# A change to a kernel

A Trainium2 kernel in Tile. Each change is traced through the code before it is run; then its result is given, and at the end why.

## The inputs

From the reference program:

~~~python
D_MODEL = 1024
BATCH = 1
SEQ = 1024
DEPTH = 2
GRID_W = 64
CTX_LEN = 256
N_MIXERS = 2
EPS = 1e-6
CHUNK = 128
A_WIDTH = 2 * D_MODEL
A_GROUPS = 8
A_GROUP_DIM = A_WIDTH // A_GROUPS
HEAD_DIM = 64
N_HEADS = D_MODEL // HEAD_DIM
N_KV_HEADS = 4
Q_PER_KV = N_HEADS // N_KV_HEADS
WINDOW = 128
BLOCK = 128
ROPE_THETA = 10000.0
N_FREQ = HEAD_DIM // 4
QKV_DIM = (N_HEADS + 2 * N_KV_HEADS) * HEAD_DIM
FFN_DIM = 2816
CONV_W = 3
N_LAYERS_A = (DEPTH + 1) // 2
N_LAYERS_B = DEPTH // 2
kernel_name = "hybrid_gmlp_swa_convglu_dit"
_drawn_inputs = setup_inputs
def setup_inputs(seed: int = 0) -> dict:
    key = jax.random.key(seed)
    ks = jax.random.split(key, 24)
    n = lambda k, shape: jax.random.normal(k, shape, jnp.float32)
    D, E, F = D_MODEL, A_WIDTH, FFN_DIM
    return {
        "x": n(ks[0], (BATCH, SEQ, D)),
        "c": n(ks[1], (BATCH, D)),
        "ctx": n(ks[2], (BATCH, CTX_LEN, D)),
        "c_ctx": n(ks[3], (D,)),
        "ada_w": n(ks[4], (DEPTH, D, 6 * D)) * (0.5 * D ** -0.5),
        "ada_b": n(ks[5], (DEPTH, 6 * D)) * 0.01,
        "norm_g": 1.0 + 0.05 * n(ks[6], (DEPTH, 4, D)),
        "a_w_in": n(ks[7], (N_LAYERS_A, D, 2 * E)) * D ** -0.5,
        "a_ln_g": 1.0 + 0.05 * n(ks[8], (N_LAYERS_A, E)),
        "a_ln_b": 0.02 * n(ks[9], (N_LAYERS_A, E)),
        "a_w_s": n(ks[10], (N_LAYERS_A, A_GROUPS, CHUNK, CHUNK)) * CHUNK ** -0.5,
        "a_b_s": 1.0 + 0.05 * n(ks[11], (N_LAYERS_A, A_GROUPS, CHUNK)),
        "a_w_out": n(ks[12], (N_LAYERS_A, E, D)) * E ** -0.5,
        "b_w_qkv": n(ks[13], (N_LAYERS_B, D, QKV_DIM)) * D ** -0.5,
        "b_b_qkv": 0.02 * n(ks[14], (N_LAYERS_B, QKV_DIM)),
        "b_sink": n(ks[15], (N_LAYERS_B, N_HEADS)),
        "b_w_o": n(ks[16], (N_LAYERS_B, N_HEADS * HEAD_DIM, D)) * (N_HEADS * HEAD_DIM) ** -0.5,
        "f_w_up": n(ks[17], (DEPTH, D, 2 * F)) * D ** -0.5,
        "f_conv_w": n(ks[18], (DEPTH, CONV_W, F)) * CONV_W ** -0.5,
        "f_conv_b": 0.02 * n(ks[19], (DEPTH, F)),
        "f_w_down": n(ks[20], (DEPTH, F, D)) * F ** -0.5,
    }
def setup_inputs(seed=0):
    import zlib
    import numpy as np
    out = dict(_drawn_inputs(seed))
    spreads = {}
    factors = {'a_ln_g': 5.141, 'a_ln_b': 8.0, 'a_b_s': 5.321, 'b_sink': 8.0, 'f_conv_b': 7.998}
    for name, (base, spread) in spreads.items():
        noise = np.random.default_rng([zlib.crc32(name.encode()), seed]).standard_normal(out[name].shape)
        drawn = base * np.exp(spread * noise) if base else spread * noise
        out[name] = __import__('jax').numpy.asarray(drawn.astype(out[name].dtype))
    for name, factor in factors.items():
        out[name] = (out[name] * factor).astype(out[name].dtype)
    return out
~~~

## The kernel

This version passes the check below. Parts that the changes do not touch are left out, as marked.

~~~python
from contextlib import ExitStack
import numpy as np
import concourse.bass as bass
import concourse.tile as tile
from concourse import mybir
from concourse.masks import make_identity
from concourse._compat import with_exitstack
F32 = mybir.dt.float32
F32R = mybir.dt.float32r
AF = mybir.ActivationFunctionType
ALU = mybir.AluOpType
P = 128
D = 1024
KD = D // P
# ... lines 15 to 19 left out
EPS = 1e-6
# ... lines 21 to 31 left out
):
    nc = tc.nc
    pins = set()
    class Engine:
        def __init__(self, eng, name):
            self.eng, self.name = eng, name
        def __getattr__(self, op):
            fn = getattr(self.eng, op)
# ... lines 40 to 45 left out
    V, S, G, T = Engine(nc.vector, "V"), Engine(nc.scalar, "S"), Engine(nc.gpsimd, "G"), Engine(nc.tensor, "T")
    Q = Engine(nc.sync, "Q")
    const = ctx.enter_context(tc.tile_pool(name="const", bufs=1))
    sb = ctx.enter_context(tc.tile_pool(name="sb", bufs=1))
    stage_pool = {}
    def open_pool(name, **leads):
# ... lines 52 to 54 left out
        stage_pool["guard"] = tc.tile_pool(name=name, bufs=1, reuse_waits="tile")
# ... lines 56 to 60 left out
    def nm(s):
        uid[0] += 1
        return f"{s}_{uid[0]}"
# ... lines 64 to 66 left out
    def sb_lead(tag):
        n = leads.pop(tag, 0)
        if n:
            G.memset(sb.tile([P, n], F32, name=nm("lead"), tag="lead" + tag, bufs=1), 0.0)
# ... lines 71 to 74 left out
    def lead(tag):
        n = stage_pool["leads"].pop(tag, 0)
        if n:
            G.memset(stage_pool["pool"].tile([P, n], F32, name=nm("lead"), tag="lead" + tag, bufs=1), 0.0)
    def t_tmp(shape=(P, 640), dt=F32):
        return stage_pool["pool"].tile(list(shape), dt, name=nm("tmp"), tag="tmp", bufs=8)
    def t_big(shape, dt=F32R):
        lead("big")
        return stage_pool["pool"].tile(list(shape), dt, name=nm("big"), tag="big", bufs=8)
# ... lines 84 to 89 left out
    def t_acc():
        return stage_pool["pool"].tile([P, 1024], F32, name=nm("acc"), tag="acc", bufs=2)
# ... lines 92 to 136 left out
    G.memset(ones_f, 1.0)
# ... lines 138 to 140 left out
    G.memset(mhalf, -0.5)
    mone = const.tile([P, 2], F32, name="mone")
    G.memset(mone, -1.0)
# ... lines 144 to 148 left out
    slots = {}
    def mod_cols(l, m, s):
        if (l, m) not in slots:
            slots[(l, m)] = len(slots)
        return modc[:, slots[(l, m)], s, :]
    def finish_cols(l, m, s, p, ks):
        dst = mod_cols(l, m, s)[:, ks]
        V.tensor_tensor(out=dst, in0=p, in1=abcols[:, 48 * l + 8 * m:48 * l + 8 * m + 8][:, ks], op=ALU.add)
        if m in (1, 4):
            o = 32 * l + (0 if m == 1 else 16)
            V.scalar_tensor_tensor(out=dst, in0=dst, scalar=1.0, in1=ngcols[:, o:o + 8][:, ks],
                                   op0=ALU.add, op1=ALU.mult)
    def ada_sums(l, m, streams, accs, space=None):
        for k in range(KD):
            raw = (space or t_raw)()
            Q.dma_start(raw, ada_w[l, k * P:(k + 1) * P, m * D:(m + 1) * D])
            for s, acc in zip(streams, accs):
                cc = ccols[:, 8 * s + k:8 * s + k + 1]
                if k == 0:
                    ins = V.tensor_scalar(out=acc, in0=raw, scalar1=cc, scalar2=None, op0=ALU.mult)
                else:
                    ins = V.scalar_tensor_tensor(out=acc, in0=raw, scalar=cc, in1=acc, op0=ALU.mult, op1=ALU.add)
                if space:
                    tc.keep_in_program_order(ins)
            yield
    def ada_gate(l, m, streams, accs, own):
        bb, ng = t_row(), t_row()
        Q.dma_start(bb, ada_b[l, m * D:(m + 1) * D].partition_broadcast(P))
        Q.dma_start(ng, norm_g[l, 1 if m == 2 else 3].partition_broadcast(P))
        for s, acc in zip(streams, accs):
            g = acc if own else t_gate()
            hi, lo = (t_row(F32R), t_row(F32R)) if own else (t_w("wh"), t_w("wl"))
            S.copy(hi, acc)
            V.tensor_sub(lo, acc, hi)
            if own or l == 1:
                yield
            for h in range(2):
                hs = slice(h * 512, (h + 1) * 512)
                p = (psA if own else psB)((P, 512))
                T.matmul(p, ones_r, hi[:, hs], start=True, stop=False)
                T.matmul(p, ones_r, lo[:, hs], start=False, stop=True)
                V.tensor_tensor(out=g[:, hs], in0=p, in1=bb[:, hs], op=ALU.add)
            V.tensor_tensor(out=g, in0=g, in1=ng, op=ALU.mult)
            gates[(l, m, s)] = g
# ... lines 193 to 199 stand in the diff
        acc = t_row()
        Q.dma_start(acc, gsum)
        bb, ng = t_row(), t_row()
        Q.dma_start(bb[0:1, :], ada_b[l:l + 1, m * D:(m + 1) * D])
        Q.dma_start(ng[0:1, :], norm_g[l, 1:2])
        hi, lo = t_row(F32R), t_row(F32R)
        S.copy(hi, acc)
        V.tensor_sub(lo, acc, hi)
        yield
        p = psA()
        for h in range(2):
            hs = slice(h * 512, (h + 1) * 512)
            T.matmul(p[:, h, :], ones_r, hi[:, hs], start=True, stop=False)
            T.matmul(p[:, h, :], ones_r, lo[:, hs], start=False, stop=True)
            V.tensor_tensor(out=acc[0:1, hs], in0=p[0:1, h, :], in1=bb[0:1, hs], op=ALU.add)
        V.tensor_tensor(out=acc[0:1, :], in0=acc[0:1, :], in1=ng[0:1, :], op=ALU.mult)
        Q.dma_start(grow, acc[0:1, :])
        yield
    def gate_back(l, m):
        g = t_gate()
        Q.dma_start(g, grow[0].partition_broadcast(P))
        gates[(l, m, 0)] = g
        yield
    def ada_cols(l, m, streams, accs, wide=False):
        for s, acc in zip(streams, accs):
            if (l, m) == (0, 0):
                p = psB()
                for k in range(KD):
                    T.matmul(p[:, k:k + 1], acc[:, k * P:(k + 1) * P], ones[:, 0:1], start=True, stop=True)
                finish_cols(l, m, s, p[:, 0:KD], slice(0, KD))
                continue
            tot = t_sm(KD)
            pw = psA((P, KD, P)) if wide else None
            for q in range(2):
                p = pw[:, 4 * q:4 * q + 4, :] if wide else psB((P, 4, P))
                for k in range(4):
                    kk = 4 * q + k
                    T.transpose(out=p[:, k, :], in_=acc[:, kk * P:(kk + 1) * P], identity=ident)
                V.tensor_reduce(out=tot[:, 4 * q:4 * q + 4], in_=p, op=ALU.add, axis=mybir.AxisListType.X)
            finish_cols(l, m, s, tot, slice(0, KD))
            if wide:
                yield
        yield
    def ada_steps(l, m, streams, own=False):
        accs = [(t_gate if own else t_acc)() for _ in streams]
        yield from ada_sums(l, m, streams, accs)
        yield from (ada_gate(l, m, streams, accs, own) if m in (2, 5) else ada_cols(l, m, streams, accs))
    gates = {}
    def chain(*gens):
        for g in gens:
            yield from g
    def woven(*gens):
        gens = list(gens)
        while gens:
            gens = [g for g in gens if next(g, 1) is None]
            yield
    def step(gen, n=1):
        for _ in range(n):
            next(gen, None)
    xs = [None] + [dr.tile([10 * P, D], F32, name=f"xs{i}") for i in range(1, 4)]
    xT = [dr.tile([P, KD, 10 * P], F32, name=f"xT{i}") for i in range(4)]
    vscr = [dr.tile([5 * P, E], F32, name=f"vscr{i}") for i in range(2)]
    qscr = dr.tile([SEQ, 2 * D], F32, name="qscr")
    qraw = dr.tile([3, P, 512], F32, name="qraw")
    oscr = dr.tile([P, KD, 2, SEQ], F32, name="oscr")
    actd = dr.tile([NF, P, SEQ + CTX], F32, name="actd")
    woscr = dr.tile([2, KD, P, 2, 512], F32, name="woscr")
    gsum = dr.tile([P, D], F32, name="gsum")
    grow = dr.tile([1, D], F32, name="grow")
    actc = dr.tile([4, NF // 2, P, 512], F32, name="actc")
    def src_row(stage, t):
        if stage == 0:
# ... lines 272 to 278 stand in the diff
            junk = spare.bitcast(mybir.dt.bfloat16)[:, 0:1024]
        r = rstT[:, nrst[0]:nrst[0] + 1]
# ... lines 281 to 292 stand in the diff
        pq = [pw[:, 4 * q:4 * q + 4, :] if wide else psB((P, 4, P)) for q in range(2)]
        for k in range(KD):
            T.transpose(out=pq[k // 4][:, k % 4, :], in_=xn[:, k * P:(k + 1) * P], identity=ident)
        for k in range(KD if mod else 0):
            gg, sh = (mod_cols(mod[0], m, 0 if t < 8 else 1)[:, k:k + 1] for m in (mod[1] + 1, mod[1]))
            if k % 2:
                V.tensor_scalar(out=xt[:, k, :], in0=pq[k // 4][:, k % 4, :], scalar1=gg, scalar2=sh,
                                op0=ALU.mult, op1=ALU.add)
            else:
                S.activation(xt[:, k, :], pq[k // 4][:, k % 4, :], AF.Identity, bias=sh, scale=gg)
        for q in range(0 if mod else 2):
            S.copy(xt[:, 4 * q:4 * q + 4, :], pq[q])
        S.dma_start(xT[stage][:, :, t * P:(t + 1) * P], xt)
        return xt
    def hk(hb, z, k):
        if (z, k // 2) not in hb:
            hb[z, k // 2] = t_big((P, 2, 640))
        return hb[z, k // 2][:, k % 2, :]
    def build(hb, stage, l, mi, segs, zeros, W, on_act=()):
        tms = {}
        def load(k):
            tms[k] = t_tmp()
            for a, b in zeros:
                G.memset(tms[k][:, a:b], 0.0)
            for col, tok, n in segs:
                Q.dma_start(tms[k][:, col:col + n], xT[stage][:, k, tok:tok + n])
        load(0)
        load(1)
        yield
        for k in range(KD):
            if k + 2 < KD:
                load(k + 2)
            tm = tms.pop(k)
            for col, tok, n in segs:
                s = 0 if tok < SEQ else 1
                gg, sh = mod_cols(l, mi + 1, s)[:, k:k + 1], mod_cols(l, mi, s)[:, k:k + 1]
                if k in on_act:
                    S.activation(tm[:, col:col + n], tm[:, col:col + n], AF.Identity, bias=sh, scale=gg)
                else:
                    V.tensor_scalar(out=tm[:, col:col + n], in0=tm[:, col:col + n], scalar1=gg, scalar2=sh,
                                    op0=ALU.mult, op1=ALU.add)
            S.copy(hk(hb, 0, k)[:, 0:W], tm[:, 0:W])
            V.tensor_sub(hk(hb, 1, k)[:, 0:W], tm[:, 0:W], hk(hb, 0, k)[:, 0:W])
            yield
    def up_cols(p, w, hb, c0, hw, halves=(0, 1)):
        wh, wl = w
        for k in range(KD):
            for i, (a, z) in enumerate(((wh, 0), (wh, 1), (wl, 0))):
                b = hk(hb, z, k)
                for h in halves:
                    T.matmul(p[:, h, :hw], a[:, k, :], b[:, c0 + h * hw:c0 + (h + 1) * hw],
                             start=(k == 0 and i == 0), stop=(k == KD - 1 and i == 2))
    def wo_steps():
        for k in range(KD):
            raw = t_raw()
            Q.dma_start(raw, w_o[0, k * P:(k + 1) * P, :])
            hi, lo = t_row(F32R), t_row(F32R)
            S.copy(hi, raw)
            V.tensor_sub(lo, raw, hi)
            for z, (w, eng) in enumerate(((hi, S), (lo, G))):
                eng.dma_start(woscr[:, k, :, z, :].rearrange("h p n -> p h n"),
                              w.bitcast(F32).rearrange("p (h n) -> p h n", h=2))
            yield
    active, mode = [], {"wide": False, "late": False}
    def tick():
        for gen in list(active):
            if next(gen, 1):
                active.remove(gen)
    def flushes(wide=False):
        while active:
            mode["wide"] = wide
            tick()
            mode["wide"] = False
            yield
    def opened(n):
        for _ in range(n):
            yield
        mode["late"] = True
    def gated(p, gate, y, part, junk):
# ... lines 372 to 378 stand in the diff
        Q.dma_start(xr, src_row(stage, t))
        y = t_row()
        ss = EPS
        for h in range(2):
            hs = slice(h * 512, (h + 1) * 512)
            ss = gated(banks[h], gate[:, hs], y[:, hs], ss, y.bitcast(mybir.dt.bfloat16)[:, 1024 * h:1024 * h + 512])
        yield 0
        r = t_sm(1)
        G.tensor_tensor(out=r, in0=ss, in1=mhalf, op=ALU.pow)
        V.scalar_tensor_tensor(out=xr, in0=y, scalar=r, in1=xr, op0=ALU.mult, op1=ALU.add)
        yield 0
        normed(xr, y, y)
        S.dma_start(xs[stage + 1][t * P:(t + 1) * P, :], xr)
        for _ in range(1 + rest):
            yield 0
        while mod and not mode["late"]:
            yield 0
        xt = flip(stage + 1, t, y, mode["wide"], mod)
        on_flip(t, xt)
    def post_norm(stage, t, y, gate, on_flip=None, spare=None, mod=None, own=False):
        xr = t_row()
        Q.dma_start(xr, src_row(stage, t))
        r = rstd_of(y, t_row() if own else None)
        yield 0
        z = t_row() if spare and not own else y
        scaled = V.scalar_tensor_tensor(out=z, in0=y, scalar=r, in1=gate, op0=ALU.mult, op1=ALU.mult)
        y = z
        if stage != 2:
            tc.keep_in_program_order(scaled)
        V.tensor_tensor(out=xr, in0=xr, in1=y, op=ALU.add)
# ... lines 409 to 416 stand in the diff
    def lazy_y():
        box = []
        def y():
            if not box:
                box.append(t_y())
            return box[0]
        return y
    def down_group(w, f0, nf, acts, joff, y, first, order, last=None, build=iter(()), mids=(), own={}):
        units = {}
        def get(h, u):
            if (h, u) not in units:
                n = min(2, nf - 2 * u)
                units[(h, u)] = w_rows(w, (f0 + 2 * u) * P, h * 512)
            return units[(h, u)]
        part = {}
        def mms(h, i, fs):
            if (h, i) not in part:
                part[(h, i)] = psB()
            j = joff[i]
            for f in fs:
                wh, wl = get(h, f // 2)
                ah, al = acts[f // 2]
                mm3(part[(h, i)], ah[:, f % 2, j:j + P], al[:, f % 2, j:j + P], wh[:, f % 2, :], wl[:, f % 2, :],
                    f == 0, f == nf - 1)
        def one(h, i, f0=0):
            mms(h, i, range(f0, nf))
            p = part.pop((h, i))
            hs = slice(h * 512, (h + 1) * 512)
            yv = y()[:, i, hs]
            if first:
                S.copy(yv, p)
            else:
                V.tensor_tensor(out=own[i][:, hs] if i in own else yv, in0=p, in1=yv, op=ALU.add)
        lead = {i: nf - 2 for i in order[:3]} if last is not None else {}
        step(build)
        if mids:
            mids[0]()
            for i in lead:
                mms(0, i, range(2))
            mids[1]()
            for i in lead:
                mms(0, i, range(2, lead[i]))
        else:
            for i in lead:
                mms(0, i, range(lead[i]))
        seq = [(h, i) for h in range(2) for i in order]
        if own:
            seq = [(0, i) for i in order[:3]] + [(1, i) for i in order] + [(0, i) for i in order[3:]]
        for n, (h, i) in enumerate(seq):
            if n and h < seq[n - 1][0]:
                units.clear()
            one(h, i, lead.get(i, 0) if h == 0 else 0)
            step(build)
            if last is not None:
                last(i, i not in [j for _, j in seq[n + 1:]])
    def finisher(stage, tiles, y, gate, order, on_flip=None, mod=None, own={}):
        def last(i, whole):
            t = tiles[i]
            if mod:
                for pn in held:
                    next(pn, None)
            elif whole:
                tick()
            if not whole:
                return
            pn = post_norm(stage, t, own.get(i, y()[:, i, :]), gate(t), on_flip, mod is not None, mod, i in own)
            next(pn)
            if not mod:
# ... lines 485 to 491 stand in the diff
        held = []
        return last
    LAT, MIX = [0, 1, 2, 3, 4], [5, 6, 7, 8, 9]
    hb0 = {}
    xn0 = t_y()
    pins.update("VSTQ")
    pA0 = psA()
    pl0 = [psB() for _ in range(4)] + [pA0[:, 0, :]]
    class AdaBlock:
        def __init__(self, k0, nk):
            self.k0, self.nk = k0, nk
            wd = nk * P
            kc = 4 // nk
            self.rvs = []
            for kq in range(KD // kc):
                rv = t_act((P, kc, 2, wd), F32)
                for s in range(2):
                    Q.dma_start(
                        rv[:, :, s, :],
                        ada_w[0, kq * kc * P:(kq + 1) * kc * P, s * D + k0 * P:s * D + k0 * P + wd]
                        .rearrange("(k p) n -> p k n", p=P))
                self.rvs += [rv[:, k] for k in range(kc)]
            self.av = t_acc()[:, 0:2 * wd].rearrange("p (s n) -> p s n", s=2)
        def accum(self, ks):
            for k in ks:
                cc = ccols[:, k:k + 1]
                if k == 0:
                    V.tensor_scalar(out=self.av, in0=self.rvs[k], scalar1=cc, scalar2=None, op0=ALU.mult)
                else:
                    V.scalar_tensor_tensor(out=self.av, in0=self.rvs[k], scalar=cc, in1=self.av,
                                           op0=ALU.mult, op1=ALU.add)
        def total(self):
            k0, nk = self.k0, self.nk
            p = pts[k0][:, 1, 256:256 + 2 * nk]
            for s in range(2):
                for n in range(nk):
                    T.matmul(p[:, s * nk + n:s * nk + n + 1], self.av[:, s, n * P:(n + 1) * P], ones[:, 0:1],
                             start=True, stop=True)
        def finish(self):
            k0, nk = self.k0, self.nk
            p = pts[k0][:, 1, 256:256 + 2 * nk]
            for s in (1, 0):
                finish_cols(0, s, 0, p[:, s * nk:(s + 1) * nk], slice(k0, k0 + nk))
    raws, w0, pts, tms = {}, {}, {}, {}
# ... lines 536 to 562 left out
    def head_mm(k, part):
        wh, wl = w0[0, k // 2]
        a, b = ((0, 0), (0, 1), (1, 0))[part]
        for i in range(5):
            T.matmul(pl0[i], hk(hb0, b, k)[:, i * P:(i + 1) * P], (wh, wl)[a][:, k % 2, :],
                     start=(k == 0 and part == 0), stop=(k == KD - 1 and part == 2))
# ... lines 569 to 584 left out
    for i, t in enumerate(LAT):
        r = rstd_of(xn0[:, i, :])
        V.tensor_scalar(out=xn0[:, i, :], in0=xn0[:, i, :], scalar1=r, scalar2=None, op0=ALU.mult)
# ... lines 588 to 690 left out
    wsc = [t_row(F32R, (P, 4, 2, P)) for _ in range(2)]
    Bs = [t_row(shape=(P, 8, P)) for _ in range(2)]
    def prep_ws():
# ... lines 694 to 711 left out
        for f in range(16):
            V.scalar_tensor_tensor(out=Bs[f // 8][:, f % 8, :], in0=p[:, f // 2, :],
                                   scalar=cols["lnb"][:, f:f + 1], in1=bb[:, f // 2 * P:(f // 2 + 1) * P],
                                   op0=ALU.mult, op1=ALU.add)
        yield
    def gmlp(si, hb, tiles, gate, extra, between, pre_last, on_flip=None, head=None, order=(0, 1, 2, 3, 4), mod=None):
# ... lines 718 to 722 left out
        for nb in range(4):
            if nb or not head:
                pA = psA()
                pl = [psB() for _ in range(4)] + [pA[:, 0, :]]
# ... lines 727 to 751 left out
        G.tensor_scalar(out=rs, in0=mv[:, :, 1], scalar1=EPS, scalar2=None, op0=ALU.add)
        G.tensor_tensor(out=rs, in0=rs, in1=mhalf.to_broadcast([P, 5]), op=ALU.pow)
        V.scalar_tensor_tensor(out=nmr, in0=mv[:, :, 0], scalar=-1.0, in1=rs, op0=ALU.mult, op1=ALU.mult)
# ... lines 755 to 757 left out
        def v_load(f):
            vs = t_row(shape=(P, 5, P))
            Q.dma_start(vs, vscr[si][:, f * P:(f + 1) * P].rearrange("(i p) c -> p i c", p=P))
            for i in range(5):
                G.tensor_scalar(out=vs[:, i, :], in0=vs[:, i, :], scalar1=rs[:, i:i + 1],
                                scalar2=nmr[:, i:i + 1], op0=ALU.mult, op1=ALU.add)
# ... lines 764 to 776 left out
        def s_part(f, wide=False):
# ... lines 778 to 784 left out
            else:
                pq = [psB((P, 2, 2 * P)) for _ in range(3)]
# ... lines 787 to 793 left out
            for z in (1, 0):
                for q in range(3):
                    n = min(2, 5 - 2 * q)
                    sq = s[:, 2 * q:2 * q + n, :]
                    V.scalar_tensor_tensor(out=sq, in0=pq[q][:, 0:n, z * P:(z + 1) * P], scalar=lg,
                                           in1=Bf.unsqueeze(1).to_broadcast([P, n, P]) if z else sq,
                                           op0=ALU.mult, op1=ALU.add)
            sf = s.rearrange("p a b -> p (a b)")
            V.tensor_tensor(out=sf, in0=sf, in1=uf, op=ALU.mult)
# ... lines 803 to 829 left out
        own = {order[-1]: t_row()} if mod else {}
        group(3, finisher(0, tiles, y, gate, order, on_flip, mod, own), pre_last(),
              (lambda: s_part(14, True), lambda: s_part(15, True)), own)
    COMBOS = ("a11", "s2", "s1", "s3", "a12", "a22", "s4")
    def split_into(dst, src):
        S.copy(dst[0], src)
        V.tensor_sub(dst[1], src, dst[0])
# ... lines 837 to 842 left out
    def weights(l, f, out, plain, loaded=None):
        wa, wb = loaded or raw_pair(l, f)
        def pair(*parts):
            hi, lo = t_w("wh"), t_w("wl")
            o = 0
            for src, names in parts:
                n = src.shape[-1]
                split_into((hi[:, o:o + n], lo[:, o:o + n]), src)
# ... lines 851 to 863 left out
        G.tensor_tensor(out=t1, in0=b12, in1=b11, op=ALU.subtract)
        G.tensor_tensor(out=t3, in0=b22, in1=b12, op=ALU.subtract)
# ... lines 866 to 876 left out
    def lat_ffn(l, stage, n0, halos, gate, between, steady, ctx=None, after=None):
# ... lines 878 to 911 left out
        def put(n, c, g, src):
            split_into([one_group(n, c, z, g) for z in range(2)], src)
        def lead_half(g):
            for c in range(2):
                r = t_row(shape=(P, 2, 2, 256))
                for q in range(2):
                    Q.dma_start(r[:, q], xT[stage][:, 4 * q + 2 * c:4 * q + 2 * c + 2, g * 512:g * 512 + 256])
# ... lines 919 to 923 left out
        def combine(g, led=False):
            tts = {}
            def load(c):
                tts[c] = [t_row(shape=(P, 2, 512)) for _ in range(2)]
                for q in range(2):
                    Q.dma_start(tts[c][q], xT[stage][:, 4 * q + 2 * c:4 * q + 2 * c + 2, g * 512:(g + 1) * 512])
# ... lines 930 to 934 left out
            for c in range(2):
                tt = tts.pop(c)
                (a11, a21), (a12, a22) = [(t[:, :, 0:256], t[:, :, 256:512]) for t in tt]
                uw = [t_row(shape=(P, 2, 2, 256)) for _ in range(2)]
# ... lines 939 to 979 left out
        def conv_gate(f, a, N, b, where):
            c = t_row()[:, 0:N]
            S.activation(c, a[:, 1:1 + N], AF.Identity, bias=cb[:, f:f + 1], scale=cw[:, NF + f:NF + f + 1])
            V.scalar_tensor_tensor(out=c, in0=a[:, 0:N], scalar=cw[:, f:f + 1], in1=c, op0=ALU.mult, op1=ALU.add)
            V.scalar_tensor_tensor(out=c, in0=a[:, 2:2 + N], scalar=cw[:, 2 * NF + f:2 * NF + f + 1], in1=c,
                                   op0=ALU.mult, op1=ALU.add)
            def rest():
                S.activation(c, c, AF.Gelu_apprx_tanh)
                cv = c.rearrange("p (h n) -> p h n", n=256) if len(b.shape) == 3 else c
                V.tensor_tensor(out=cv, in0=cv, in1=b, op=ALU.mult)
# ... lines 990 to 1012 left out
        def lead_in():
# ... lines 1014 to 1018 left out
            def halves(src):
                hl = [t_w("w" + z) for z in "hl"]
                split_into(hl, src)
# ... lines 1022 to 1049 left out
        def up_ctx(f, nxt, fill):
            W, more = next_weights(nxt)
            banks = [psB() for _ in range(2)]
            for bank, names in zip(banks, (("b11", "b21"), ("b12", "b22"))):
# ... lines 1054 to 1058 left out
                if bank is banks[0]:
                    a = t_edged(1028)
                    for e in (0, 1 + CTX):
                        G.memset(a[:, e:e + 1], 0.0)
# ... lines 1063 to 1067 left out
        def up_plain(f, nxt, fill):
# ... lines 1069 to 1071 left out
            for pair_, half in ((("b11", "b21"), X), (("b12", "b22"), Y)):
                for q in range(2):
                    for k in range(4):
# ... lines 1075 to 1079 left out
                        for out, src in ((half[:, 0:256 + lead], first), ((X2 if half is X else Y2)[:, 0:256], second)):
                            st, sp = q == 0 and k == 0, q == 1 and k == 3
                            xh, xl = (t[:, kk, :] for t in src)
# ... lines 1083 to 1087 left out
                if half is X:
                    a = t_edged(1028)
                    G.memset(a[:, 0:1], 0.0)
# ... lines 1091 to 1093 left out
                    G.tensor_copy(keep[:, f:f + 1], a[:, 512:513])
            step(more, 9)
            conv_gate(f, a, 512, pY[:, :, 0:256], 0)
        def up(f, groups, nxt):
# ... lines 1098 to 1137 left out
            if groups[0] == 0:
                G.memset(a[:, 0:1], 0.0)
            else:
                G.tensor_copy(a[:, 0:1], keep[:, f:f + 1])
            G.memset(a[:, 1 + N:2 + N], 0.0)
# ... lines 1143 to 1162 left out
        else:
            for _ in combine(0):
# ... lines 1165 to 1190 left out
        left = down_blocks(l, stage, gate, pairs, pair_sums(len(pairs) - 1, *pairs[-1]), early, ctx is not None)
        if ctx is not None:
            ctx_down(l, stage, gate, after, pairs, *left)
    def down_blocks(l, stage, gate, pairs, rest, early, inner):
# ... lines 1195 to 1204 left out
        first = [(a_tile("h"), a_tile("l")) for _ in range(3)]
# ... lines 1206 to 1210 left out
        def w_part(dst, g, second, h):
            for j, m in enumerate(members[g]):
                f = pairs[m][second]
                Q.dma_start(dst[:, j * 512:(j + 1) * 512], w_down[l][f * P:(f + 1) * P, h * 512:(h + 1) * 512])
# ... lines 1215 to 1220 left out
        def fetch(p, g):
# ... lines 1222 to 1240 left out
            if p == "p1":
                src = r1[g]
            elif p == "p6":
                V.tensor_sub(r1[g][:, 0:n], r12[g][:, 0:n], r1[g][:, 0:n])
                src = t_row()
                V.tensor_sub(src[:, 0:n], r22[g][:, 0:n], r1[g][:, 0:n])
            elif p == "p7":
                src = t_row()
                V.tensor_sub(src[:, 0:n], r22[g][:, 0:n], r12[g][:, 0:n])
            elif p == "p5":
                src = r1[g]
            elif p == "p3":
                src = r22[g]
            else:
                src = t_row()
                w_part(src, g, 1, 0)
                if p == "p4":
                    V.tensor_sub(src[:, 0:n], src[:, 0:n], r22[g][:, 0:n])
                    V.tensor_tensor(out=src[:, 0:n], in0=src[:, 0:n], in1=r1[g][:, 0:n], op=ALU.add)
# ... lines 1260 to 1264 left out
            else:
                wl = [t_w("w" + z) for z in "hl"]
                split_into([t[:, 0:n] for t in wl], src[:, 0:n])
            ready[p, g] = hl, wl
        def mms(bank, p, g, js, i, first, last):
            (ah, al), (wh, wl) = ready[p, g]
            for j in js:
                ws = slice(j * 512, (j + 1) * 512)
                tk = slice(j * 512 + i * P, j * 512 + (i + 1) * P)
                T.matmul(bank, ah[:, tk], wh[:, ws], start=first, stop=False, skip_group_check=True)
                T.matmul(bank, ah[:, tk], wl[:, ws], start=False, stop=False, skip_group_check=True)
                T.matmul(bank, al[:, tk], wh[:, ws], start=False, stop=last and j == js[-1], skip_group_check=True)
                first = False
        pa = [psA() for _ in range(2)]
        A = [pa[i // 2][:, i % 2, :] for i in range(4)]
        B = {}
        def after(p, i):
            hi, lo = ys[i], ys[i + 4]
            if p == "p1":
                S.copy(s1[i], A[i])
            elif p == "p2":
                parts[i] = gated(A[i], gate(i)[:, 0:512], hi[:, 0:512], EPS, junk(512))
            elif p == "p6":
                V.tensor_tensor(out=hi[:, 512:1024], in0=B[i], in1=s1[i], op=ALU.add)
            elif p == "p7":
                V.tensor_tensor(out=lo[:, 512:1024], in0=B[i], in1=s1[i], op=ALU.add)
            elif p == "p4":
                V.tensor_tensor(out=lo[:, 0:512], in0=B[i], in1=s1[i], op=ALU.add)
            elif p == "p5":
                V.tensor_tensor(out=lo[:, 512:1024], in0=C[i], in1=lo[:, 512:1024], op=ALU.add)
            else:
                V.tensor_tensor(out=hi[:, 512:1024], in0=C[i], in1=hi[:, 512:1024], op=ALU.add)
        def junk(n):
            return pool.tile([P, 1024], mybir.dt.bfloat16, name=nm("junk"), tag="junk", bufs=2)[:, 0:n]
        def leave(t, ss):
            if inner:
                active.append(lat_tail(stage, t, ys[t], ss, flips))
                return
            xr = t_row()
            Q.dma_start(xr[:, 0:1024], src_row(stage, t))
            r = t_sm(1)
            G.tensor_tensor(out=r, in0=ss, in1=mhalf, op=ALU.pow)
            for q in range(2):
                hs = slice(q * 512, (q + 1) * 512)
                V.scalar_tensor_tensor(out=xr[:, hs], in0=ys[t][:, hs], scalar=r, in1=xr[:, hs],
                                       op0=ALU.mult, op1=ALU.add)
                Q.dma_start(out[0, t * P:(t + 1) * P, hs], xr[:, hs])
# ... lines 1312 to 1319 stand in the diff
        seq = [(p, g) for p in order for g in range(NG)]
        TAIL = 3
        got = 0
        for n, (p, g) in enumerate(seq[:-TAIL]):
            while got < min(n + 3, len(seq)):
                fetch(*seq[got])
                got += 1
            if g == 0:
                if p == "p6":
                    B = [psB() for _ in range(4)]
                elif p == "p5":
                    pc = [psA() for _ in range(2)]
                    C = [pc[i // 2][:, i % 2, :] for i in range(4)]
            banks = A if p in ("p1", "p2") else B if p in ("p6", "p7", "p4") else C
            fresh = g == 0 and p in ("p1", "p6", "p5")
            for j in range(len(members[g])):
                for i in range(4):
                    last = g == NG - 1 and j == len(members[g]) - 1
                    mms(banks[i], p, g, [j], i, fresh and j == 0, last)
                    if last:
                        after(p, i)
            if p == "p5" and g == NG - 1:
                chores += range(4, 8)
            elif chores:
                lower(chores.pop(0))
            if p == "p1" and g > 1:
                step(rest, 2)
            if inner and (p, g) == ("p3", 0):
                for r, (c, z) in enumerate(((0, 0), (0, 1), (1, 0), (1, 1))):
                    rows[c, z, 0] = kept("r1%d" % (r + 2))
                    w_part(rows[c, z, 0], c, z, 0)
            if inner:
                tick()
        while got < len(seq):
            fetch(*seq[got])
            got += 1
        for i in (0, 2, 1, 3):
            while chores and not inner:
                lower(chores.pop(0))
            for p, g in seq[-TAIL:]:
                mms(C[i], p, g, list(range(len(members[g]))), i, False, g == NG - 1)
            after("p3", i)
            ss = gated(ys[i][:, 512:1024], gate(i)[:, 512:1024], ys[i][:, 512:1024], parts[i], junk(512))
            leave(i, ss)
            if inner:
                tick()
        for t in chores:
            lower(t)
        rows.update({(g, 0, 1): r for g, r in enumerate(r12)})
        rows.update({(g, 1, 1): r22[g] for g in range(2)})
        return members, rows, w_part, flips
    def lat_tail(stage, t, y, ss, flips):
        xr = t_row()
        Q.dma_start(xr, src_row(stage, t))
        r = t_sm(1)
# ... lines 1375 to 1386 stand in the diff
                return
            n = min(4, NF - k)
            raw = t_raw()
            Q.dma_start(raw[:, 0:n * CTX].rearrange("p (k c) -> p k c", k=n),
                        actd[k:k + n, :, SEQ:].rearrange("k p c -> p k c"))
            hl = (t_w("wh"), t_w("wl")) if k == 0 else (t_row(F32R), t_row(F32R))
            S.copy(hl[0][:, 0:n * CTX], raw[:, 0:n * CTX])
            V.tensor_sub(hl[1][:, 0:n * CTX], raw[:, 0:n * CTX], hl[0][:, 0:n * CTX])
            ac.update({k + j: [t[:, j * CTX:(j + 1) * CTX] for t in hl] for j in range(n)})
        load(0)
        seen = 0
        for g in range(len(members)):
            for z in range(2):
                fs = [pairs[m][z] for m in members[g]]
                n = 512 * len(fs)
                if z and g + 1 < len(members):
                    load(4 * g + 4)
                ws = []
                for h in range(2):
                    raw = rows.get((g, z, h))
                    if raw is None:
                        raw = t_raw()
                        w_part(raw, g, z, h)
                    ws.append((t_w("wh"), t_w("wl")))
                    split_into([t[:, 0:n] for t in ws[h]], raw[:, 0:n])
                for h in range(2):
                    hi, lo = ws[h]
                    for j, f in enumerate(fs):
                        hs = slice(j * 512, (j + 1) * 512)
                        for i in range(2):
                            tk = slice(i * P, (i + 1) * P)
                            mm3(banks[i][h], ac[f][0][:, tk], ac[f][1][:, tk], hi[:, hs], lo[:, hs],
                                g == 0 and z == 0 and j == 0, seen + j == NF - 1)
                    if h == 0 and len(fs) < 2:
                        continue
# ... lines 1422 to 1428 stand in the diff
        for i in range(2):
            active.append(late_norm(stage, 8 + i, banks[i], gate(8 + i), None, lambda t, xt: None, 2))
        tick()
        for _ in build_h:
            pass
    hold = {}
    def gate_of(l, m):
        return lambda t: gates[(l, m, 0 if t < 8 else 1)]
    def flip0():
        xr = {}
        for n in range(len(MIX) + 1):
            if n < len(MIX):
                xr[n] = t_row()
                Q.dma_start(xr[n], src_row(0, MIX[n]))
                normed(xr[n], xr[n])
            if n >= 1:
                flip(0, MIX[n - 1], xr[n - 1], True)
            yield
    def pre_b0():
        hold["h"] = {}
        return build(hold["h"], 0, 0, 0, [(0, 5 * P, 3 * P), (3 * P, SEQ, 256)], [], 640)
    gmlp(0, hb0, LAT, gate_of(0, 2),
         chain(ada_steps(0, 0, (1,)), ada_steps(0, 1, (1,)), ada_steps(0, 2, (0, 1)), ada_steps(1, 3, (0,)),
               ada_steps(1, 4, (0,))),
         chain(more_cols(), prep_ws(), flip0()), pre_b0, head=(pl0, w0_next))
    ctx_h = {"done": set(), "W": {}}
    def first_weights():
        for _ in range(9):
            yield
        yield from weights(0, 0, ctx_h["W"], True)
    def on_ctx(t, xt):
        if t < 8:
            return
        if not ctx_h["done"]:
            for q in range(2):
                for z in range(2):
                    ctx_h[z, q] = t_row(F32R, (P, 4, CTX))
        ctx_h["done"].add(t)
        cs = slice((t - 8) * P, (t - 7) * P)
        for q in range(2):
            S.copy(ctx_h[0, q][:, :, cs], xt[:, 4 * q:4 * q + 4, :])
            V.tensor_sub(ctx_h[1, q][:, :, cs], xt[:, 4 * q:4 * q + 4, :], ctx_h[0, q][:, :, cs])
    gmlp(1, hold["h"], MIX, gate_of(0, 2), chain(ada_steps(0, 3, (0, 1)), ada_steps(0, 4, (0, 1)), ada_steps(1, 0, (0, 1)), ada_steps(1, 1, (0, 1))),
         flushes(True), lambda: woven(first_weights(), gate_sums(1, 2)), on_ctx, order=(3, 4, 0, 1, 2), mod=(0, 3))
# ... lines 1473 to 1484 left out
    kst = [t_act((P, 5, 256), F32) for _ in range(2)]
    def rope_apply(dst, src, t, nh, scaled):
        o = 64 if scaled else 0
        Sb = rp[:, t, o + 32:o + 64].unsqueeze(1).to_broadcast([P, nh, 32])
        sv = src.rearrange("p (h j d) -> p h j d", j=2, d=32)
        dv = dst.rearrange("p (h j d) -> p h j d", j=2, d=32)
        w1 = t_tmp((P, 2, nh, 32))
        G.tensor_tensor(out=w1[:, 0], in0=sv[:, :, 1, :], in1=Sb, op=ALU.mult)
        G.tensor_tensor(out=w1[:, 1], in0=sv[:, :, 0, :], in1=Sb, op=ALU.mult)
        Cc = rp[:, t, o:o + 32].unsqueeze(1).unsqueeze(1).to_broadcast([P, nh, 2, 32])
        V.tensor_tensor(out=dv, in0=sv, in1=Cc, op=ALU.mult)
        V.tensor_tensor(out=dv[:, :, 0, :], in0=dv[:, :, 0, :], in1=w1[:, 0], op=ALU.subtract)
        V.tensor_tensor(out=dv[:, :, 1, :], in0=dv[:, :, 1, :], in1=w1[:, 1], op=ALU.add)
    kdup = {}
    def prep_k(t, kd=None):
# ... lines 1500 to 1502 left out
        for j in range(2):
            G.tensor_copy(kd[:, :, j, :], kv)
# ... lines 1505 to 1520 left out
        V.tensor_tensor(out=w, in0=w, in1=bqk[:, blk * 512:(blk + 1) * 512], op=ALU.add)
# ... lines 1522 to 1530 left out
    def run_post(n=1):
        for _ in range(n):
# ... lines 1533 to 1602 left out
    def first_k(g):
        KH[g], KL[g] = t_big((P, 1280)), t_big((P, 1280))
# ... lines 1605 to 1637 left out
    G.memset(maskw, 0.0)
    mask = maskw[:, 256:640]
    G.affine_select(out=mask, in_=mask, compare_op=ALU.is_ge, fill=BIG, base=0,
                    pattern=[[1, 384]], channel_multiplier=-1)
    G.affine_select(out=mask, in_=mask, compare_op=ALU.is_ge, fill=BIG, base=256,
# ... lines 1643 to 1647 left out
    V.tensor_scalar(out=nsnk, in0=snk, scalar1=-1.0, scalar2=None, op0=ALU.mult)
    pairs = [(j, g, pr) for j in range(8) for g in range(4) for pr in range(2)]
    HEAD = 2
    def softmax(Pt, mx, es, dn, h0, NK):
        G.tensor_tensor(out=es, in0=snk[:, h0:h0 + 2], in1=mx[:, 0:2], op=ALU.add)
# ... lines 1653 to 1656 left out
        G.tensor_tensor(out=dn, in0=dn, in1=es, op=ALU.add)
        G.tensor_tensor(out=dn, in0=dn, in1=mone, op=ALU.pow)
        for h in range(2):
            G.tensor_scalar(out=Pt[h][:, 0:NK], in0=Pt[h][:, 0:NK], scalar1=dn[:, h:h + 1], scalar2=0.0,
                            op0=ALU.mult, op1=ALU.add)
    def merged(j, g, pr):
        return 8 <= 8 * j + 2 * g + pr < NM
    def att_a(j, g, pr):
# ... lines 1665 to 1671 left out
        if merged(j, g, pr):
            for h in range(2):
                lh = qs[:, 2 * pr + h, :]
                sl = psA()
                for dst, c in ((sl[:, 0, 0:256], 1024), (sl[:, 0, 256:512], k0 * P), (sl[:, 1, 0:P], k0 * P + 256)):
                    n = dst.shape[-1]
                    T.matmul(dst, lh, KH[g][:, c:c + n], start=True, stop=False)
                    T.matmul(dst, lh, KL[g][:, c:c + n], start=False, stop=True)
# ... lines 1680 to 1749 left out
    def o_steps(tiles):
# ... lines 1751 to 1782 left out
        for i in range(nt):
            active.append(post_norm(2, tiles[i], ys[i], gates[(1, 2, 0)], on_flip=on4, mod=(1, 3)))
# ... lines 1785 to 1830 left out
    def last_o():
        tiles = sorted(last_rows)
        acc = [psA() for _ in range(2)]
        for k in range(KD):
# ... lines 1835 to 1839 left out
            for i, t in enumerate(tiles):
                oh, ol_ = last_rows[t]
                for h in range(2):
                    hs = slice(h * 512, (h + 1) * 512)
                    mm3(acc[h][:, i, :], oh[:, k, :], ol_[:, k, :], hi[:, hs], lo[:, hs], k == 0, k == KD - 1)
            tick()
            yield
        for i, t in enumerate(tiles):
            active.append(late_norm(2, t, [acc[h][:, i, :] for h in range(2)], gates[(1, 2, 0)], (1, 3), on4))
# ... lines 1849 to 1865 left out
def kernel(**inputs):
# ... lines 1867 to 1869 left out
    from concourse import mybir as _mybir
    from concourse.bass_utils import run_bass_kernel_spmd as _run
# ... lines 1872 to 1887 left out
~~~

## The check

Each version is built for the chip and then run in the instruction-level simulator with its race detector on. The run must end, and the outputs must be finite and agree with the reference within bounds. A version can fail by a data race, a semaphore race, a deadlock, NaN or inf, wrong values, a read of memory that it has not written, or a refusal by the build. The simulator fills memory that was never written with NaN and refuses most reads of bytes that still belong to an earlier tile. Tile gives a tile its slot at its first write; tiles of one tag take their slots in the order in which the code first writes them, while other ready work may be reordered; a deadlock over slots is found when the kernel is built.

## Change 1, to the kernel above

~~~diff
--- before.py
+++ after.py
@@ -193,7 +193,7 @@
         yield
     def gate_sums(l, m):
         acc = t_acc()
-        yield from ada_sums(l, m, (0,), [acc])
+        yield from ada_sums(l, m, (0,), [acc], lambda: t_big((P, 1024), F32))
         S.dma_start(gsum, acc)
         yield
     def gate_row(l, m):
@@ -272,7 +272,7 @@
             return x_in[0, t * P:(t + 1) * P, :] if t < 8 else ctx_in[0, (t - 8) * P:(t - 7) * P, :]
         return xs[stage][t * P:(t + 1) * P, :]
     nrst = [0]
-    def rstd_of(src, spare=None):
+    def rstd_of(src, spare=None, eng=G):
         if spare is None:
             junk = t_tmp((P, 1024), mybir.dt.bfloat16)
         else:
@@ -281,12 +281,12 @@
         nrst[0] += 1
         ss = t_sm(1)
         S.activation(junk, src, AF.Square, accum_out=ss)
-        G.tensor_scalar(out=ss, in0=ss, scalar1=1.0 / D, scalar2=EPS, op0=ALU.mult, op1=ALU.add)
+        eng.tensor_scalar(out=ss, in0=ss, scalar1=1.0 / D, scalar2=EPS, op0=ALU.mult, op1=ALU.add)
         G.tensor_tensor(out=r, in0=ss, in1=mhalf, op=ALU.pow)
         return r
-    def normed(src, dst, spare=None):
-        r = rstd_of(src, spare)
-        G.tensor_scalar(out=dst, in0=src, scalar1=r, scalar2=0.0, op0=ALU.mult, op1=ALU.add)
+    def normed(src, dst, spare=None, eng=G):
+        r = rstd_of(src, spare, eng)
+        eng.tensor_scalar(out=dst, in0=src, scalar1=r, scalar2=0.0, op0=ALU.mult, op1=ALU.add)
     def flip(stage, t, xn, wide=False, mod=None):
         xt = t_row(shape=(P, KD, P))
         pw = psA((P, KD, P)) if wide else None
@@ -372,7 +372,7 @@
         ss = t_sm(1)
         S.activation(junk, p, AF.Square, accum_out=ss)
         tc.keep_in_program_order(V.tensor_tensor(out=y, in0=p, in1=gate, op=ALU.mult))
-        G.tensor_scalar(out=ss, in0=ss, scalar1=1.0 / D, scalar2=part, op0=ALU.mult, op1=ALU.add)
+        V.tensor_scalar(out=ss, in0=ss, scalar1=1.0 / D, scalar2=part, op0=ALU.mult, op1=ALU.add)
         return ss
     def late_norm(stage, t, banks, gate, mod, on_flip, rest=0):
         xr = t_row()
@@ -409,8 +409,8 @@
         yield 0
         normed(xr, y, y if spare else None)
         S.dma_start(xs[stage + 1][t * P:(t + 1) * P, :], xr)
-        yield 0
-        yield 0
+        for _ in range(3 if mod and stage == 0 and t < 8 else 2):
+            yield 0
         xt = flip(stage + 1, t, y, mode["wide"], mod)
         if on_flip:
             on_flip(t, xt)
@@ -485,7 +485,7 @@
                 active.append(pn)
                 return
             held.append(pn)
-            if len(held) > 3:
+            if len(held) > 2:
                 active.append(pn)
             if i in own:
                 next(pn)
@@ -1312,8 +1312,8 @@
         def lower(t):
             ss = t_sm(1)
             S.activation(junk(1024), ys[t], AF.Square, accum_out=ss)
-            G.tensor_scalar(out=ss, in0=ss, scalar1=1.0 / D, scalar2=EPS, op0=ALU.mult, op1=ALU.add)
             V.tensor_tensor(out=ys[t], in0=ys[t], in1=gate(t), op=ALU.mult)
+            V.tensor_scalar(out=ss, in0=ss, scalar1=1.0 / D, scalar2=EPS, op0=ALU.mult, op1=ALU.add)
             leave(t, ss)
         parts, flips, chores, rows = {}, {}, [], {}
         order = ("p1", "p2", "p6", "p7", "p4", "p5", "p3")
@@ -1375,12 +1375,12 @@
         G.tensor_tensor(out=r, in0=ss, in1=mhalf, op=ALU.pow)
         V.scalar_tensor_tensor(out=xr, in0=y, scalar=r, in1=xr, op0=ALU.mult, op1=ALU.add)
         yield 0
-        normed(xr, y, y)
+        normed(xr, y, y, V)
         S.dma_start(xs[stage + 1][t * P:(t + 1) * P, :], xr)
         flips[t] = lambda: flip(stage + 1, t, y, True)
     def ctx_down(l, stage, gate, after, pairs, members, rows, w_part, flips):
         banks = [[psB() for h in range(2)] for i in range(2)]
-        ac, turn, place = {}, {1: 4, 2: 5, 3: 6, 4: 0, 6: 2, 8: 1, 10: 3, 11: 7}, 0
+        ac, turn, place = {}, {1: 4, 2: 5, 3: 6, 4: 0, 5: 2, 6: 1, 8: 3, 9: 7}, 0
         build_h = after()
         def load(k):
             if k >= NF:
@@ -1422,7 +1422,7 @@
                     tick()
                     if place in turn:
                         flips.pop(turn[place])()
-                    if place > 10:
+                    if place > 9:
                         step(build_h)
                     place += 1
                 seen += len(fs)
~~~

### Trace

1. Hunks in order.
- `gate_sums`: the staging tile of `ada_sums` moves from `t_raw` to tag "big" (bufs=8), shape (P, 1024) F32. A true `space` also turns on `tc.keep_in_program_order(ins)`.
- `rstd_of` and `normed` gain `eng=G`.
- `gated`: the small affine on `ss` moves from G to V.
- `post_norm`: three yields instead of two for `mod and stage == 0 and t < 8`.
- `finisher`: `len(held) > 3` becomes `> 2`.
- `lower`: the affine moves to V, after the gate product.
- `lat_tail`: `normed(xr, y, y, V)`.
- `ctx_down`: new `turn` places, and `build_h` is stepped from place 10 instead of 11.

2. Size of the new tile. Tag "big" already holds `t_big((P, 2, 640))`, which is 2·640·4 = 5120 bytes per partition. The new tile is 4096 bytes. A tag's slot is sized to its largest tile, so there is no growth. `lead("big")` pops its entry once, and `n` is 0 afterwards. Shape (P, 1024) matches the DMA source `ada_w[l, kP:(k+1)P, mD:(m+1)D]`. The DMA fills the whole tile before V reads it.

3. Are the eight "big" slots free when `gate_sums` first writes one? `gmlp(1, hold["h"], ...)` owns z in {0, 1} times k//2 in 0..3, which is 8 tiles, so all slots are taken. The new tile needs one of them released by its last reader.
In `down_group` the first `step(build)` stands before `mids[0]()`. `woven` then advances both generators: `first_weights` yields, and `gate_sums` issues the k=0 DMA. That write therefore comes ahead of `s_part(14, True)` and `s_part(15, True)`.
If a matmul written after this point read hb and itself depended on this DMA, the build could deadlock. The printed part of `s_part` reads `pq`, `Bf`, `lg` and `uf`, none of them hb. `uf` is an already evacuated product. The u matmuls and the body of `group` are left out, so where their last hb read stands cannot be seen.
In `gmlp(0)` the comparable `build` writes its first hk tile at its second step, after the mids, so that case does not settle this one. With u produced before `group(3, ...)`, the DMA waits only on earlier T instructions, and no cycle follows from the printed lines.

4. The k=0 V instruction is kept in order and waits for that DMA. A cycle would need an hb reader to wait on this V instruction or its DMA, and no printed line shows one. For k=1..7 there are seven more tiles, one per step. Each is released after its V read, and eight slots cover them. `acc` is written at k=0 before any read, then sent by `S.dma_start(gsum, acc)`.

5. `woven` step counts. `gate_sums` takes eight yields for the sums and one for the store. `down_group` steps once plus ten times, 11 in all. The staging change alters no count, so `gsum` is still written inside the window.

6. Engine changes. `V.tensor_scalar(out=ss, in0=ss, scalar1=1.0 / D, scalar2=part, ...)` has `part` either as float EPS or as a [P,1] fp32 tile. The Trainium skill's VectorE page allows a scalar to be an immediate or a [P,1] operand. `ss` is fp32 in SBUF, written by S through `accum_out`. Tile orders S to V, then V to the G `pow`, by tracked accesses. `r` returns from G to V in `normed`, also tracked. In `gated` the old G read of `part` becomes a V read of the previous half's result. That is a same-engine read-after-write, which the skill says needs a semaphore, and Tile generates it.

7. `lower`. S reads `ys[t]` for Square, V then multiplies in place, and V then scales `ss`. The square still sees the ungated values, because the V write after the S read is a tracked hazard. `leave(t, ss)` follows both. The values are unchanged.

8. Does a `post_norm` generator get lost with the extra yield? For `order=(3, 4, 0, 1, 2)` with `own` on 2, seq is (0,3) (0,4) (0,0) (1,3) (1,4) (1,0) (1,1) (1,2) (0,1) (0,2). Whole tiles complete at n = 3, 4, 5, 8, 9.
- Tile 8 (i=3) gets calls at n=3..7. The fifth runs its flip, with two yields since t ≥ 8.
- Tile 9 gets n=4..8, and its flip comes at n=8.
- Tile 5 (i=0) gets n=5..9, five calls. It now needs six, so it must outlive `held`.

At n=5 it is the third entry, and `len(held) > 2` puts it in `active`. Under the old `> 3` it would have been dropped; the two hunks match. Tiles 6 and 7 enter at n=8 and n=9, each with two calls made. They need four ticks now instead of three.

9. Do those ticks come before the readers of `xT[1]`? Tiles 5, 6 and 7 cover columns 640 to 1024. `combine(0)` reads columns 0 to 512, which are tiles 0 to 3. The later group, which does touch them, is fetched further on. The lines holding the ticks between are left out (1473 to 1484 and parts of `lat_ffn`), so the exact count is not visible. The printed code gives no reader ahead of the flip.

10. `ctx_down` places. `load(4 * g + 4)` with four f per group and NF=22 means six groups. Five give 4 places each and the last gives 2, so 22 places. The new keys 1, 2, 3, 4, 5, 6, 8, 9 pop tiles 4, 5, 6, 0, 2, 1, 3, 7, all eight once each.
Is every `flips[t]` set in time? `lat_tail` needs two calls. In `down_blocks`, tiles 4 to 6 are lowered during p3, g=0..2. The final loop goes 0, 2, 1, 3 with one tick each, then tile 7 is lowered last. So on entry tile 3 has one call and tile 7 none. Place 0 ticks: 3 finishes, 7 gets its first. Place 1 ticks: 7 finishes. Tiles 2, 1, 3 and 7 are popped at 5, 6, 8 and 9, well after. No KeyError.

11. `build_h` starts at place 10 by `place > 9`, one after the last flip at place 9. Its `xT` loads are thus written after every flip's DMA, and DRAM dependencies are tracked. PSUM: `flip(..., True)` takes one psA, while the four `banks` are psB. Consecutive wide flips at places 1 to 6 rotate psA slots freed by `S.copy`, which depends on nothing later. The `xt` row is released by its own store.

12. Weighing. The counts in `turn`, `held` and the extra yield agree with each other, and the engine moves are legal and tracked. The riskiest new access is the "big" write at the first build step while hb fills the tag. `s_part` reading `uf` rather than hb closes it as far as the print goes. The rest depends on the omitted u placement and on the ticks for tiles 6 and 7. A slot deadlock would come first if either is wrong; the forecast is a pass.

Verdict before the run: it passes the check (chance of passing: 77 in 100).

### Result

The version passed the check. It also gave the right result on a Trainium2 chip.

## Why change 1 passed

A near version produced NaN or inf:

~~~text
NonfiniteError: xT1_96 has 32768 nan elements, 25%
~~~

From that version to this one:

~~~diff
--- before.py
+++ after.py
@@ -486,5 +486,5 @@
                 return
             held.append(pn)
-            if len(held) > 3:
+            if len(held) > 2:
                 active.append(pn)
             if i in own:
~~~

The easiest break is between the longer delay and the list that drives it. `for _ in range(3 if mod and stage == 0 and t < 8 else 2)` makes a latent tile's `flip` come on its sixth `next` instead of its fifth. With `order=(3, 4, 0, 1, 2)` and the `own` order of `seq`, tile 5 becomes whole at n=5. It gets one call there and four from `for pn in held`, at n=6 to 9: five in all. The sixth must come from `tick()`, which serves only `active`. Tile 5 is the third entry of `held`, so `if len(held) > 2` passes it on.

The near version differs only in `> 3`. Tile 5 then stays in `held`, which nobody steps after n=9, and its flip, with `S.dma_start(xT[stage][:, :, t * P:(t + 1) * P], xt)`, is never issued.

The message fits. 32768 being 25% means 131072 elements examined, the size of the load `[P, 2, 512]` in `combine`. A quarter is 128 columns, one tile, and with g=1 the columns 512 to 1024 include tile 5's. That this load raised it is likely; the message does not name it. The rule comes from the code, and the NaN from the simulator's fill of unwritten memory.

The trace in hindsight. Step 8 decided it: five calls against six needed, with the third entry handed to `active`. The recount agrees, and the near version's run confirms its "Under the old `> 3` it would have been dropped". One sentence of step 12 is false: "A slot deadlock would come first if either is wrong" does not hold for the ticks, since a flip that comes too late or never leaves its columns of `xT` unwritten, and the near version's missing flip gave NaN, not a deadlock.

Step 12 ranked the "big" write as riskiest, while the near failure lies in the `held` threshold. Steps 3 and 4 rested on left-out hb readers, and step 9 on unseen ticks. The pass settles both doubts for this build: no slot deadlock, and tiles 6 and 7 got their four further ticks before their columns were read.

To carry over. When a change adds a yield to a generator driven by a list that stops being stepped, count each instance's calls against those it needs, and check that every one falling short is handed to the driver that continues.
